# A change to a kernel

A Trainium2 kernel in Tile. Each change is traced through the code before it is run; then its result is given, and at the end why.

## The inputs

From the reference program:

~~~python
D_MODEL = 1024
BATCH = 1
SEQ = 256
DEPTH = 4
N_MIXERS = 3
HEAD_DIM = 64
RMS_EPS = 1e-6
NSA_HEADS = 16
NSA_GROUPS = 4
NSA_REP = NSA_HEADS // NSA_GROUPS
NSA_KV = NSA_GROUPS * HEAD_DIM
CMP_BLOCK = 32
CMP_STRIDE = 16
CMP_HIDDEN = 256
SLC_BLOCK = 64
SLC_TOPK = 16
WINDOW = 512
WIN_QBLOCK = 128
NSA_Q_CHUNK = 64
NSA_IN = NSA_HEADS * HEAD_DIM + 6 * NSA_KV + 3 * NSA_HEADS
NSA_SPLITS = [NSA_HEADS * HEAD_DIM + i * NSA_KV for i in range(7)]
MOBA_HEADS = 16
MOBA_BLOCK = 256
MOBA_TOPK = 3
MOBA_Q_CHUNK = 32
CONV_WIDTH = 3
D_FF = -(-8 * D_MODEL // (3 * 256)) * 256
kernel_name = "hybrid_nsa_moba_shortconv_trunk"
_drawn_inputs = setup_inputs
def setup_inputs(seed: int = 0) -> dict:
    key = jax.random.key(seed)
    ks = jax.random.split(key, 20)
    f32 = jnp.float32
    n_a = (DEPTH + 2) // 3
    n_b = (DEPTH + 1) // 3
    n_c = DEPTH // 3
    def w(k, shape, fan_in):
        return jax.random.normal(k, shape, f32) * (fan_in ** -0.5)
    def gain(k, shape):
        return 1.0 + 0.02 * jax.random.normal(k, shape, f32)
    return {
        "x": jax.random.normal(ks[0], (BATCH, SEQ, D_MODEL), f32),
        "norm_mix": gain(ks[1], (DEPTH, D_MODEL)),
        "norm_ffn": gain(ks[2], (DEPTH, D_MODEL)),
        "norm_final": gain(ks[3], (D_MODEL,)),
        "ffn_w_gate": w(ks[4], (DEPTH, D_MODEL, D_FF), D_MODEL),
        "ffn_w_up": w(ks[5], (DEPTH, D_MODEL, D_FF), D_MODEL),
        "ffn_w_down": w(ks[6], (DEPTH, D_FF, D_MODEL), D_FF),
        "nsa_w_in": w(ks[7], (n_a, D_MODEL, NSA_IN), D_MODEL),
        "nsa_w_out": w(ks[8], (n_a, NSA_HEADS * HEAD_DIM, D_MODEL), NSA_HEADS * HEAD_DIM),
        "nsa_cmp_pos_k": 0.1 * jax.random.normal(ks[9], (n_a, CMP_BLOCK, HEAD_DIM), f32),
        "nsa_cmp_pos_v": 0.1 * jax.random.normal(ks[10], (n_a, CMP_BLOCK, HEAD_DIM), f32),
        "nsa_cmp_k_w1": w(ks[11], (n_a, CMP_BLOCK * HEAD_DIM, CMP_HIDDEN), CMP_BLOCK * HEAD_DIM),
        "nsa_cmp_k_w2": w(ks[12], (n_a, CMP_HIDDEN, HEAD_DIM), CMP_HIDDEN),
        "nsa_cmp_v_w1": w(ks[13], (n_a, CMP_BLOCK * HEAD_DIM, CMP_HIDDEN), CMP_BLOCK * HEAD_DIM),
        "nsa_cmp_v_w2": w(ks[14], (n_a, CMP_HIDDEN, HEAD_DIM), CMP_HIDDEN),
        "moba_w_in": w(ks[15], (n_b, D_MODEL, 3 * MOBA_HEADS * HEAD_DIM), D_MODEL),
        "moba_w_out": w(ks[16], (n_b, MOBA_HEADS * HEAD_DIM, D_MODEL), MOBA_HEADS * HEAD_DIM),
        "conv_w_in": w(ks[17], (n_c, D_MODEL, 3 * D_MODEL), D_MODEL),
        "conv_w": w(ks[18], (n_c, CONV_WIDTH, D_MODEL), CONV_WIDTH),
        "conv_w_out": w(ks[19], (n_c, D_MODEL, D_MODEL), D_MODEL),
    }
def setup_inputs(seed=0):
    import zlib
    import numpy as np
    out = dict(_drawn_inputs(seed))
    spreads = {}
    factors = {'norm_final': 3.001, 'nsa_cmp_pos_k': 6.399}
    for name, (base, spread) in spreads.items():
        noise = np.random.default_rng([zlib.crc32(name.encode()), seed]).standard_normal(out[name].shape)
        drawn = base * np.exp(spread * noise) if base else spread * noise
        out[name] = __import__('jax').numpy.asarray(drawn.astype(out[name].dtype))
    for name, factor in factors.items():
        out[name] = (out[name] * factor).astype(out[name].dtype)
    return out
~~~

## The kernel

This version passes the check below.

~~~python
from contextlib import ExitStack
import numpy as np
import concourse.bass as bass
import concourse.tile as tile
from concourse import mybir
from concourse.masks import make_identity
F32 = mybir.dt.float32
F32R = mybir.dt.float32r
AF = mybir.ActivationFunctionType
OP = mybir.AluOpType
AX = mybir.AxisListType
PSUM = bass.MemoryType.PSUM
P = 128
D = 1024
S = 256
KT = D // P
NT = S // P
DFF = 2816
FT = DFF // P
DH = 64
EPS = 1e-6
QSCALE = 0.125
NEG = -3.0e38
PART = 8
LAYERS = range(4)
AHEAD = 5
RAW_BUFS = 4
W_BUFS = 5
PR_BUFS = 4
FF_BUFS = 24
ROW_BUFS = 7
PT_BUFS = 5
PS_BUFS = {"A": 4, "B": 3, "C": 1}
NSA_ORDER = ("A K0 q K3 F q F K1 F q F E G K2 q C c0 s D q s T t0 V q s T P q P s T P q T s "
             "c1 s P T t1 s P T s P T P T P").split()
MOBA_ORDER = ("V0 k k V1 q q k k s s q q T s k q s P T k T P q s P T q q P T k s T k s P s P T T P P").split()
LO = {"V": "vp", "q": "vp", "nsa_out": "p", "moba_out": "vvvp", "G": "vvp", "K": "vp", "A": "vp", "moba_q": "p", "moba_V": "vp", "moba_k": "vvvp"}
HI = {"q": "aav", "A": "aav", "G": "aav", "K": "av", "nsa_out": "a", "moba_out": "v", "moba_k": "avv", "moba_V": "aav", "moba_q": "avv", "V": "a"}
OUT_BANKS = "AAAB"
CMP_BANK = "B"
GELU = "vector"
CONE = "vector"
NPAIR = 8
NCMP = 15
TANH_C = 0.7978845608028654
class Kernel:
    def __init__(self, ctx, tc, ap):
        self.tc, self.nc, self.ap = tc, tc.nc, ap
        self.const = ctx.enter_context(tc.tile_pool(name="const", bufs=1))
        self.wp = ctx.enter_context(tc.tile_pool(name="wp", bufs=3))
        self.work = ctx.enter_context(tc.tile_pool(name="work", bufs=2))
        self.ps = ctx.enter_context(tc.tile_pool(name="ps", bufs=2, space=PSUM))
        self.pos = 0
        self.raw = {}
        self.parts = {}
        self.nblk = ap["w"].shape[0]
        self.names = [step for step, name, _, c in stream()
                      for _ in range(len(c) // P * (FT if name == "ffn_w_down" else 4 if step == "F" else KT))][::PART]
        self.n = 0
    def uid(self, s):
        self.n += 1
        return f"{s}_{self.n}"
    def sb(self, shape, tag, dt=F32, bufs=2):
        return self.work.tile(shape, dt, tag=tag, name=self.uid(tag), bufs=bufs)
    def ff(self, shape, dt=F32R):
        return self.work.tile(shape, dt, tag="ff", name=self.uid("ff"), bufs=FF_BUFS)
    def row(self):
        return self.sb([P, S], "row", bufs=ROW_BUFS)
    def bank(self, tag):
        return self.ps.tile([P, 512], F32, tag=tag, name=self.uid("ps" + tag), bufs=PS_BUFS[tag])
    def load_part(self, q, cut=1):
        t = self.wp.tile([P, PART * P], F32, tag="raw", name=f"raw{q}", bufs=RAW_BUFS)
        n = PART * P // cut
        for i in range(cut):
            self.nc.sync.dma_start(t[:, i * n:(i + 1) * n], self.ap["w"][q, :, i * n:(i + 1) * n])
        self.raw[q] = t
    def split_part(self, q):
        nc = self.nc
        if self.names[q] == "F":
            t = self.wp.tile([P, PART * P], F32, tag="whi", name=f"wf{q}", bufs=W_BUFS)
            nc.sync.dma_start(t, self.ap["w"][q])
            self.parts[q] = (t, t)
            return
        if q not in self.raw:
            self.load_part(q)
        src = self.raw.pop(q)
        hi = self.wp.tile([P, PART * P], F32R, tag="whi", name=f"whi{q}", bufs=W_BUFS)
        lo = self.wp.tile([P, PART * P], F32R, tag="wlo", name=f"wlo{q}", bufs=W_BUFS)
        lo_eng, hi_eng = (e.get(self.names[q], d) for e, d in ((LO, "v"), (HI, "a")))
        eng = {"p": nc.gpsimd, "v": nc.vector}[lo_eng[q % len(lo_eng)] if q >= 4 else "v"]
        copy = {"a": nc.scalar.copy, "v": nc.vector.tensor_copy}[hi_eng[q % len(hi_eng)] if q >= 4 else "a"]
        n = PART * P // (2 if q < 4 else 1)
        for o in range(0, PART * P, n):
            c = slice(o, o + n)
            copy(hi[:, c], src[:, c])
            eng.tensor_tensor(out=lo[:, c], in0=src[:, c], in1=hi[:, c].bitcast(F32), op=OP.subtract)
        self.parts[q] = (hi, lo)
    def take(self, n=1):
        q, o = divmod(self.pos, PART)
        assert o + n <= PART
        for x in range(q, min(q + AHEAD, self.nblk)):
            if x not in self.parts:
                self.split_part(x)
        self.pos += n
        hi, lo = self.parts[q]
        return hi[:, o * P:(o + n) * P], lo[:, o * P:(o + n) * P]
    def mm3(self, out, wt, act, first, last):
        mm = self.nc.tensor.matmul
        mm(out, wt[0], act[0], start=first, stop=False)
        mm(out, wt[0], act[1], start=False, stop=False)
        mm(out, wt[1], act[0], start=False, stop=last)
    def group_wide(self, outs, acts):
        mm = self.nc.tensor.matmul
        m, n = len(outs), len(acts)
        todo = [(k, o) for k in range(n) for o in range(m)]
        while todo:
            size = min(PART - self.pos % PART, len(todo))
            run = [(k, o, self.take()) for k, o in todo[:size]]
            todo = todo[size:]
            if not todo and self.sums is None:
                self.rms_sums()
            def high(of):
                for k, o, w in of:
                    mm(outs[o], w[0], acts[k].rearrange("p i s -> p (i s)"), start=(k == 0), stop=(k == n - 1))
            high(x for x in run if x[0] < n - 1)
            for k, o, w in run:
                mm(outs[o][:, :S], w[1], acts[k][:, 0, :], start=False, stop=False)
            high(x for x in run if x[0] == n - 1)
    def group(self, outs, acts):
        n = len(acts)
        for k, a in enumerate(acts):
            if k == n - 1 and self.sums is None:
                self.rms_sums()
            for o in outs:
                self.mm3(o, self.take(), (a[:, 0, :], a[:, 1, :]), k == 0, k == n - 1)
    def group_low_last(self, outs, acts):
        mm = self.nc.tensor.matmul
        tiles = [(a, i, self.take()) for a in acts for i in range(len(outs))]
        for n, (a, i, w) in enumerate(tiles):
            for part in range(2):
                mm(outs[i], w[0], a[:, part, :], start=(n < len(outs) and part == 0), stop=False)
        self.rms_sums()
        for n, (a, i, w) in enumerate(tiles):
            mm(outs[i], w[1], a[:, 0, :], start=False, stop=(n >= len(tiles) - len(outs)))
    def split(self, dst, src):
        self.nc.scalar.copy(dst[:, 0], src)
        self.nc.vector.tensor_tensor(out=dst[:, 1], in0=src, in1=dst[:, 0].bitcast(F32), op=OP.subtract)
    def prep(self, k, norm):
        nc = self.nc
        h = self.h[k]
        g = self.gain[:, norm, k:k + 1]
        if k == 0:
            self.at = [None] * KT
            self.scaled_rows = []
            self.ssq = None
        if norm < 8:
            a = self.work.tile([P, 2, S], F32R, tag="at", name=self.uid("at"), bufs=8)
            nc.vector.tensor_scalar(a[:, 0, :], h, g, None, op0=OP.mult)
            nc.vector.scalar_tensor_tensor(a[:, 1, :], h, g, a[:, 0, :].bitcast(F32), op0=OP.mult, op1=OP.subtract)
            self.at[k] = a
        else:
            hg = self.row()
            nc.vector.tensor_scalar(hg, h, g, None, op0=OP.mult)
            self.scaled_rows.append(hg)
        if k == 0:
            self.ssq = self.sb([P, S], "ssq", bufs=1)
            nc.scalar.activation(self.ssq, h, AF.Square)
            return
        sq = self.row()
        nc.scalar.activation(sq, h, AF.Square)
        if k < KT - 1:
            (nc.gpsimd if norm else nc.vector).tensor_tensor(out=self.ssq, in0=self.ssq, in1=sq, op=OP.add)
        else:
            self.sq = sq
    def turn_rows(self, k):
        if k == 0:
            self.turned = [[self.bank(c) for _ in range(NT)] for c in "AB"]
        for t in range(NT):
            c = slice(k % 4 * P, (k % 4 + 1) * P)
            self.nc.tensor.transpose(self.turned[k // 4][t][:, c], self.scaled_rows[k][:, t * P:(t + 1) * P],
                                     self.ident)
    def rms_sums(self):
        nc = self.nc
        pt = self.sums = self.bank("C" if self.norm == 8 else "B")
        for t in range(NT):
            c = slice(t * P, (t + 1) * P)
            nc.tensor.matmul(pt[:, t:t + 1], self.ssq[:, c], self.ones, start=True, stop=False)
            nc.tensor.matmul(pt[:, t:t + 1], self.sq[:, c], self.ones, start=False, stop=True)
    def rms_tokens(self):
        nc = self.nc
        v = self.sb([P, NT], "var")
        nc.vector.tensor_scalar(v, self.sums[:, :NT], 1.0 / D, EPS, op0=OP.mult, op1=OP.add)
        self.rstd = self.sb([P, NT], "rstd")
        nc.gpsimd.tensor_tensor(out=self.rstd, in0=v, in1=self.mhalf, op=OP.pow)
    def rms_rows(self):
        nc = self.nc
        pb = self.bank("B")
        for t in range(NT):
            nc.tensor.transpose(pb[:, t * P:(t + 1) * P], self.rstd[:, t:t + 1].to_broadcast([P, P]), self.ident)
        self.rb = self.sb([P, S], "rb", bufs=1)
        nc.vector.tensor_copy(self.rb, pb[:, :S])
    def begin(self, norm):
        self.norm, self.sums, self.rstd, self.rb = norm, None, None, None
        self.late = []
        return self.at
    def project(self, puts, at):
        ps = [self.bank("AABB"[i])[:, :S] for i in range(len(puts))]
        (self.group if self.pos else self.group_low_last)(ps, at)
        self.late += zip(puts, ps)
        if self.rstd is None:
            self.rms_tokens()
            return
        if self.rb is None:
            self.rms_rows()
        for put, p in self.late:
            put(p)
        self.late = []
    def out_proj(self, acts, norm):
        m = 0
        for n in (4, 1, 1, 1, 1):
            ps = [self.bank(OUT_BANKS[i]) for i in range(n)]
            self.group_wide(ps, acts)
            for i, p in enumerate(ps):
                h = self.h[m + i]
                self.nc.vector.tensor_tensor(out=h, in0=p[:, :S], in1=h, op=OP.add)
                self.nc.vector.tensor_tensor(out=h, in0=p[:, S:], in1=h, op=OP.add)
            for i in range(n):
                self.prep(m + i, norm)
            if norm == 8:
                for k in range(max(m - 4, 0), m + n - 4):
                    self.turn_rows(k)
            m += n
    def ffn(self, norm):
        nc, at = self.nc, self.begin(norm)
        mm = nc.tensor.matmul
        hs = []
        q = P // 4
        def hidden(banks, n):
            turned = self.sb([P, NT, n * P], "pt", bufs=PT_BUFS)
            for t, (pg, pu) in enumerate(banks):
                r = self.rstd[:, t:t + 1]
                sg, hf = (self.sb([P, n * P], "pr", bufs=PR_BUFS) for _ in range(2))
                nc.scalar.activation(sg, pg, AF.Silu, scale=r)
                nc.vector.scalar_tensor_tensor(hf, pu, r, sg, op0=OP.mult, op1=OP.mult)
                nc.vector.transpose(turned[:, t], hf)
            rows = self.sb([P, NT, 4, n * q], "pt", bufs=PT_BUFS)
            for a in range(4):
                for b in range(4):
                    nc.sync.dma_start(rows[b * q:(b + 1) * q, :, a], turned[a * q:(a + 1) * q, :, b * n * q:(b + 1) * n * q])
            r3 = rows.rearrange("p t a f -> p (t a) f")
            for c in range(n):
                h2 = self.ff([P, 2, S])
                d = h2.rearrange("p i (a j) -> p i a j", j=q)
                self.split(d, r3[:, :, c * q:(c + 1) * q])
                hs.append(h2)
        for g in range(0, FT, 4):
            n = min(4, FT - g)
            if n == 4:
                banks = [[self.bank(c) for c in row] for row in (("BB", "BC") if g % 8 else ("AA", "AA"))]
                outs = banks
            else:
                outs = [[self.bank("B")] for _ in range(NT)]
                banks = [(o[:, :S], o[:, S:]) for o, in outs]
            for k, a in enumerate(at):
                if k == KT - 1 and self.sums is None:
                    self.rms_sums()
                w = [self.take(4) for _ in outs[0]]
                for t in range(NT):
                    s = slice(t * P, (t + 1) * P)
                    for o, (hi, lo) in zip(outs[t], w):
                        mm(o, a[:, 0, s], hi, start=(k == 0), stop=False)
                        mm(o, a[:, 0, s], lo, start=False, stop=False)
                        mm(o, a[:, 1, s], hi, start=False, stop=(k == KT - 1))
            if self.rstd is None:
                self.rms_tokens()
            hidden(banks, n)
        self.out_proj(hs, norm + 1)
    def scaled(self, p):
        f = self.row()
        self.nc.vector.tensor_tensor(out=f, in0=p, in1=self.rb, op=OP.mult)
        return f
    def values(self, at, put):
        ws = [self.take(4) for _ in range(KT)]
        ps = [self.bank("A") for _ in range(NT)]
        mm = self.nc.tensor.matmul
        for k, a in enumerate(at):
            if k == KT - 1 and self.sums is None:
                self.rms_sums()
            for t, p in enumerate(ps):
                s = slice(t * P, (t + 1) * P)
                mm(p, a[:, 0, s], ws[k][0], start=(k == 0), stop=False)
                mm(p, a[:, 0, s], ws[k][1], start=False, stop=False)
                mm(p, a[:, 1, s], ws[k][0], start=False, stop=(k == KT - 1))
        if self.rstd is None:
            self.rms_tokens()
        for t, p in enumerate(ps):
            put(t, p)
    def softmax(self, cols, gates):
        nc = self.nc
        pr = self.sb([P, 3 * S], "pr", bufs=PR_BUFS)
        mn = self.sb([P, 4], "mn", bufs=3)
        den = self.sb([P, 4], "den", bufs=3)
        rc = self.sb([P, 4], "rc", bufs=3)
        for j, (src, c) in enumerate(cols):
            n = c.stop - c.start
            nc.vector.tensor_tensor_reduce(pr[:, c], src, self.mask[:, S - n:], -QSCALE, 3.0e38, OP.add, OP.min,
                                           mn[:, j:j + 1])
        for j, (src, c) in enumerate(cols):
            nc.scalar.activation(pr[:, c], pr[:, c], AF.Exp, bias=mn[:, j:j + 1],
                                 scale=-1.0, accum_out=den[:, j:j + 1])
        nc.vector.reciprocal(rc, den)
        for j, (src, c) in enumerate(cols):
            nc.gpsimd.tensor_scalar(pr[:, c], pr[:, c], rc[:, j:j + 1], gates[j], op0=OP.mult, op1=OP.mult)
        return pr
    def steps(self, order, does):
        n = {}
        for step in order:
            k = step[0]
            n[k] = int(step[1:]) if step[1:] else n.get(k, -1) + 1
            does[k](n[k])
    def put_keys(self, dst, p):
        nc = self.nc
        f = self.scaled(p)
        for i in range(2):
            r = slice(i * DH, (i + 1) * DH)
            nc.scalar.copy(dst[r, 0, i, :], f[r])
            nc.vector.tensor_tensor(out=dst[r, 1, i, :], in0=f[r], in1=dst[r, 0, i, :].bitcast(F32), op=OP.subtract)
    def pad_keys(self):
        for kt in self.keys:
            for a in range(2):
                self.nc.gpsimd.memset(kt[(1 - a) * DH:(2 - a) * DH, :, a, :].bitcast(F32), 0.0)
    def moba(self, norm):
        nc, at = self.nc, self.begin(norm)
        mm = nc.tensor.matmul
        v = [[], []]
        def put_values(t, p):
            r = self.rstd[:, t:t + 1]
            for c in range(2):
                x = self.ff([P, 2, S])
                src = p[:, c * S:(c + 1) * S]
                nc.scalar.activation(x[:, 0, :], src, AF.Identity, scale=r)
                nc.vector.scalar_tensor_tensor(x[:, 1, :], src, r, x[:, 0, :].bitcast(F32), op0=OP.mult,
                                               op1=OP.subtract)
                v[t].append(x)
        qs, outs, prs, pend = [], [], [], []
        def project_k(p):
            self.project([lambda x: self.put_keys(self.keys[p % 4], x)], at)
        def project_q(p):
            q = self.ff([P, 2, S])
            self.project([lambda x: self.split(q, self.scaled(x))], at)
            qs.append(q)
        def scores(p):
            q, kt = qs[p], self.keys[p % 4]
            s = []
            for t in range(NT):
                n = (t + 1) * P
                o = self.bank("A")[:, :2 * n].rearrange("p (a s) -> p a s", a=2)
                c = slice(t * P, (t + 1) * P)
                mm(o, q[:, 0, c], kt[:, 0, :, :n], start=True, stop=False)
                mm(o, q[:, 1, c], kt[:, 0, :, :n], start=False, stop=False)
                mm(o, q[:, 0, c], kt[:, 1, :, :n], start=False, stop=True)
                s.append(o)
            cols = [(s[t][:, i], slice((t + i) * S if t else i * P, (t + i + 1) * S if t else (i + 1) * P))
                    for t in range(NT) for i in range(2)]
            prs.append(self.softmax(cols, [1.0] * 4))
        def turn(p):
            pr = prs[p]
            b0, b1 = self.bank("B"), self.bank("B")
            for i in range(2):
                nc.tensor.transpose(b0[:, i * S:i * S + P], pr[:, i * P:(i + 1) * P], self.ident)
                o = (1 + i) * S
                nc.tensor.transpose(b0[:, i * S + P:(i + 1) * S], pr[:, o:o + P], self.ident)
                nc.tensor.transpose(b1[:, i * P:(i + 1) * P], pr[:, o + P:o + S], self.ident)
            t0 = self.sb([P, 2, 512], "pt", F32R, bufs=PT_BUFS)
            t1 = self.sb([P, 2, S], "pt", F32R, bufs=PT_BUFS)
            self.split(t0, b0)
            self.split(t1, b1[:, :S])
            pend.append((t0, t1))
        def weigh(p):
            t0, t1 = pend[p]
            o = self.bank("C")
            c = slice((p % 2) * P, (p % 2 + 1) * P)
            v0, v1 = ([v[t][p // 2][:, i, c] for i in range(2)] for t in range(2))
            self.mm3(o, v0, (t0[:, 0], t0[:, 1]), True, False)
            x = [t1[:, i].rearrange("p (a s) -> p a s", a=2) for i in range(2)]
            self.mm3(o.rearrange("p (a s) -> p a s", a=2)[:, :, P:], v1, x, False, True)
            d = self.ff([P, 2, S])
            for i in range(2):
                r = slice(i * DH, (i + 1) * DH)
                src = o[r, i * S:(i + 1) * S]
                nc.scalar.copy(d[r, 0, :], src)
                nc.vector.tensor_tensor(out=d[r, 1, :], in0=src, in1=d[r, 0, :].bitcast(F32), op=OP.subtract)
            outs.append(d)
        self.steps(MOBA_ORDER, {"V": lambda _: self.values(at, put_values), "k": project_k, "q": project_q,
                                "s": scores, "T": turn, "P": weigh})
        self.out_proj(outs, norm + 1)
    def nsa(self, j, norm):
        nc, at = self.nc, self.begin(norm)
        mm = nc.tensor.matmul
        w2 = self.sb([P, 2, 2, P], "w2", bufs=1)
        nc.sync.dma_start(w2, self.ap["w2"][j])
        pos = self.sb([P, 2, 16], "pos", bufs=1)
        nc.sync.dma_start(pos, self.ap["cpos"][j])
        xs = [self.sb([P, 656], "pt", bufs=PT_BUFS) for _ in range(2)]
        for a in range(2):
            nc.gpsimd.memset(xs[a][:, 512:], 0.0)
            x = xs[a][:, 512:640].rearrange("p (r c) -> p r c", c=16)
            for i in range(2):
                nc.vector.tensor_copy(x[:, :, i], pos[:, a, 8 * i:8 * i + 8])
        def put_raw(a, gp):
            def put(p):
                f = self.scaled(p)
                for i in range(2):
                    src = f[i * DH:(i + 1) * DH].rearrange("p (c r i) -> p i r c", i=2, r=8)
                    o = (2 * gp + i) * P
                    dst = xs[a][:, o:o + P].rearrange("p (r c) -> p r c", c=16)
                    nc.vector.tensor_copy(dst[:DH], src[:, 0])
                    nc.scalar.copy(dst[DH:], src[:, 1])
            return put
        def project_raw(_):
            self.project([put_raw(a, gp) for a in range(2) for gp in range(2)], at)
        def put_keys(b, gp):
            def put(p):
                f = self.scaled(p)
                for i in range(2):
                    kk = self.keys[2 * gp + i]
                    r, o = slice(i * DH, (i + 1) * DH), slice((1 - i) * DH, (2 - i) * DH)
                    nc.scalar.copy(kk[r, 0, b, :], f[r])
                    nc.scalar.copy(kk[o, 0, b, :], f[r])
                    for eng, d in ((nc.vector, r), (nc.gpsimd, o)):
                        eng.tensor_tensor(out=kk[d, 1, b, :], in0=f[r], in1=kk[r, 0, b, :].bitcast(F32),
                                          op=OP.subtract)
            return put
        gates = self.sb([P, NT, 48], "gates", bufs=1)
        def put_gates(p):
            f = self.scaled(p)
            pg = self.bank("B")
            for t in range(NT):
                nc.tensor.transpose(pg[:, t * P:(t + 1) * P], f[:, t * P:(t + 1) * P], self.ident)
            nc.scalar.activation(gates, pg[:, :S].rearrange("p (t c) -> p t c", t=NT)[:, :, 80:], AF.Exp, scale=-1.0)
            nc.vector.tensor_scalar(gates, gates, 1.0, None, op0=OP.add)
            nc.vector.reciprocal(gates, gates)
        qs = []
        def project_q(_):
            q = self.ff([P, 2, S])
            def put(p):
                f = self.scaled(p)
                for i in range(2):
                    r, o = slice(i * DH, (i + 1) * DH), slice((1 - i) * DH, (2 - i) * DH)
                    nc.scalar.copy(q[r, i, :], f[r])
                    nc.vector.tensor_tensor(out=q[o, i, :], in0=f[r], in1=q[r, i, :].bitcast(F32), op=OP.subtract)
            self.project([put], at)
            qs.append(q)
        hidden, vc, zk = [], [], self.zk
        pc = []
        def compress(n):
            if n == 0:
                pc.append(self.bank("B")[:, :320].rearrange("p (n c) -> p n c", n=4))
            for jj in range(4 * n, 4 * n + 4):
                w = self.take(4)[0]
                for i in range(4):
                    a, hf = divmod(i, 2)
                    x = xs[a]
                    src = bass.AP(tensor=x.tensor, offset=x.offset + jj % 8 * 16 + jj // 8,
                                  ap=[list(x.ap[0]), [P, 5], [1, 16]])
                    mm(pc[0][:, 2 * hf + a], w[:, i * P:(i + 1) * P], src, start=(jj == 0 and i == 0),
                       stop=(jj == 15), skip_group_check=True)
        def activate(_):
            eng = getattr(nc, GELU)
            p4 = pc[0]
            pb = self.sb([P, 4], "pb", bufs=1)
            nc.vector.tensor_copy(pb, p4[:, :, 64])
            x, ht = self.row(), self.row()
            x4 = x.rearrange("p (n c) -> p n c", n=4)
            nc.vector.tensor_tensor(out=x4, in0=p4[:, :, :64], in1=pb[:, :, None].to_broadcast([P, 4, DH]), op=OP.add)
            nc.scalar.activation(ht, x, AF.Square)
            eng.tensor_scalar(ht, ht, 0.044715, 1.0, op0=OP.mult, op1=OP.add)
            eng.tensor_tensor(out=ht, in0=ht, in1=x, op=OP.mult)
            nc.scalar.activation(ht, ht, AF.Tanh, scale=TANH_C)
            eng.tensor_scalar(ht, ht, 1.0, 0.5, op0=OP.add, op1=OP.mult)
            eng.tensor_tensor(out=x, in0=ht, in1=x, op=OP.mult)
            hidden.append(x.rearrange("p (i c) -> p i c", i=2))
        def compress_keys(_):
            gt = hidden[0]
            pk = self.bank("B")
            for i in range(2):
                mm(pk[:, :DH], w2[:, 0, i, :], gt[:, i, :DH], start=(i == 0), stop=(i == 1))
            src = pk[:, :DH].rearrange("p (g c) -> p g c", g=4)
            nc.scalar.copy(zk[:, :, 112:128], src)
            nc.vector.tensor_tensor(out=zk[:, :, 240:256], in0=src, in1=zk[:, :, 112:128].bitcast(F32), op=OP.subtract)
        def compress_values(_):
            gt = hidden[0]
            pv = self.bank("B")
            reps = []
            for g in range(4):
                rep = self.row().rearrange("p (i a c) -> p i a c", i=2, c=16)
                c = slice(DH + g * 16, DH + g * 16 + 16)
                nc.vector.tensor_copy(rep, gt[:, :, None, c].to_broadcast([P, 2, 8, 16]))
                reps.append(rep)
                x = self.ff([P, 4, P])
                nc.gpsimd.memset(x.bitcast(F32), 0.0)
                vc.append(x)
            for g in range(4):
                for i in range(2):
                    mm(pv[:, g * P:(g + 1) * P], reps[g][:, i].rearrange("p a c -> p (a c)"), w2[:, 1, i, :],
                       start=(i == 0), stop=(i == 1))
            for g in range(4):
                x, o = vc[g], g * P
                for r in range(4):
                    rows = slice(r * 32, (r + 1) * 32)
                    nc.scalar.copy(x[rows, r, :DH], pv[rows, o:o + DH])
                    nc.vector.tensor_tensor(out=x[rows, r, DH:], in0=pv[rows, o + DH:o + P],
                                            in1=x[rows, r, :DH].bitcast(F32), op=OP.subtract)
        ptc = self.sb([P, 4, S], "ptc", F32R, bufs=1)
        phs = []
        def compressed(gp):
            p = self.bank(CMP_BANK)
            for i in range(8):
                q = qs[4 * gp + i // 2][:, i % 2, :]
                for n, c in enumerate((112, 240)):
                    mm(p[:, :S], zk[:, 2 * gp + i // 4, c - 16 * i:c - 16 * i + P], q, start=(i == 0 and n == 0),
                       stop=(i == 7 and n == 1))
            sc = self.row()
            nc.scalar.copy(sc, p[:, :S])
            pq = self.bank(CMP_BANK)
            for t in range(NT):
                nc.tensor.transpose(pq[:, t * P:(t + 1) * P], sc[:, t * P:(t + 1) * P], self.ident)
            pc = self.row()
            p3 = pc.rearrange("p (h c) -> p h c", c=16)
            nc.vector.tensor_tensor(out=pc, in0=pq[:, :S], in1=self.cneg, op=OP.add)
            mx = self.sb([P, 16], "cmx")
            bc = mx[:, :, None].to_broadcast([P, 16, 16])
            nc.vector.tensor_reduce(out=mx, in_=p3, op=OP.max, axis=AX.X)
            nc.vector.tensor_tensor(out=p3, in0=p3, in1=bc, op=OP.subtract)
            nc.scalar.activation(pc, pc, AF.Exp, scale=QSCALE)
            getattr(nc, CONE).tensor_tensor(out=pc, in0=pc, in1=self.cone, op=OP.mult)
            nc.vector.tensor_reduce(out=mx, in_=p3, op=OP.add, axis=AX.X)
            nc.vector.tensor_scalar(mx, mx, 1e-30, None, op0=OP.max)
            nc.vector.reciprocal(mx, mx)
            m2 = mx.rearrange("p (t h) -> p t h", t=NT)
            nc.vector.tensor_tensor(out=m2, in0=m2, in1=gates[:, :, 8 * gp:8 * gp + 8], op=OP.mult)
            nc.vector.tensor_tensor(out=p3, in0=p3, in1=bc, op=OP.mult)
            ph = self.sb([P, 16, 2, 16], "ph", F32R, bufs=1)
            nc.scalar.copy(ph[:, :, 0, :], p3)
            nc.vector.tensor_tensor(out=ph[:, :, 1, :], in0=p3, in1=ph[:, :, 0, :].bitcast(F32), op=OP.subtract)
            phs.append(ph)
        def turn_compressed(gp):
            ph = phs[gp]
            pf = ph.bitcast(F32).rearrange("p (t g r) i c -> p t g (r i c)", t=NT, g=2)
            pt = self.bank(CMP_BANK)
            for g in range(2):
                for t in range(NT):
                    nc.tensor.transpose(pt[:, g * S + t * P:g * S + (t + 1) * P], pf[:, t, g, :], self.ident)
            nc.scalar.copy(ptc[:, 2 * gp:2 * gp + 2, :], pt.rearrange("p (g s) -> p g s", g=2))
        v = [[], []]
        def put_values(t, p):
            r = self.rstd[:, t:t + 1]
            for b in range(2):
                v[t].append([])
                for gp in range(2):
                    x = self.ff([P, 2, 3, DH])
                    o = b * S + gp * P
                    src = p[:, o:o + P].rearrange("p (g d) -> p g d", g=2)
                    nc.scalar.activation(x[:, :, 0::2, :], src[:, :, None, :].to_broadcast([P, 2, 2, DH]),
                                         AF.Identity, scale=r)
                    nc.vector.scalar_tensor_tensor(x[:, :, 1, :], src, r, x[:, :, 0, :].bitcast(F32), op0=OP.mult,
                                                   op1=OP.subtract)
                    v[t][b].append(x.rearrange("p g i d -> p g (i d)"))
        def scores(p):
            kk = self.keys[p // 2]
            s0 = self.bank("A").rearrange("p (i b s) -> p i b s", i=2, b=2)
            s1 = [self.bank("A").rearrange("p (b s) -> p b s", b=2) for _ in range(2)]
            for i in range(2):
                for n in range(2):
                    mm(s0[:, i], qs[p][:, i, :P], kk[:, n, :, :P], start=(n == 0), stop=(n == 1))
            for i in range(2):
                for n in range(2):
                    mm(s1[i], qs[p][:, i, P:], kk[:, n], start=(n == 0), stop=(n == 1))
            prs.append([])
            for i in range(2):
                cols = [(s0[:, i, b], slice(b * P, (b + 1) * P)) for b in range(2)]
                cols += [(s1[i][:, b], slice((1 + b) * S, (2 + b) * S)) for b in range(2)]
                h = 2 * p + i
                g = [gates[:, t, 16 * (b + 1) + h:16 * (b + 1) + h + 1] for t in range(2) for b in range(2)]
                prs[p].append(self.softmax(cols, g))
        prs, pend, outs = [], [], []
        def turn(p):
            b0, b1 = [self.bank("B") for _ in range(2)], self.bank("B")
            for i, pr in enumerate(prs[p]):
                for b in range(2):
                    c = (1 + b) * S
                    nc.tensor.transpose(b0[b][:, i * S:i * S + P], pr[:, b * P:(b + 1) * P], self.ident)
                    nc.tensor.transpose(b0[b][:, i * S + P:(i + 1) * S], pr[:, c:c + P], self.ident)
                    nc.tensor.transpose(b1[:, b * S + i * P:b * S + (i + 1) * P], pr[:, c + P:c + S], self.ident)
            t0 = []
            for b in range(2):
                x = self.sb([P, 2, 512], "pt", F32R, bufs=PT_BUFS)
                self.split(x, b0[b])
                t0.append(x)
            t1 = self.sb([P, 2, 512], "pt", F32R, bufs=PT_BUFS)
            self.split(t1, b1)
            pend.append((t0, t1))
        def weigh(p):
            g, (t0, t1) = p // 2, pend[p]
            o = self.bank("C")
            o3 = o.rearrange("p (i s) -> p i s", i=2)
            for b in range(2):
                for n in range(2):
                    c = slice(n * DH, n * DH + P)
                    mm(o, v[0][b][g // 2][:, g % 2, c], t0[b][:, n], start=(b == 0 and n == 0), stop=False)
            for b in range(2):
                for n in range(2):
                    c = slice(n * DH, n * DH + P)
                    x = t1[:, n, b * S:(b + 1) * S].rearrange("p (i s) -> p i s", i=2)
                    mm(o3[:, :, P:], v[1][b][g // 2][:, g % 2, c], x, start=False, stop=False)
            for i in range(2):
                mm(o3[:, i], vc[g][:, 2 * (p % 2) + i, :], ptc[:, g, :], start=False, stop=(i == 1))
            low = self.sb([P, 2, S], "gu")
            nc.scalar.copy(low[DH:], o3[DH:])
            f = self.row()
            for i in range(2):
                nc.vector.tensor_tensor(out=f[i * DH:(i + 1) * DH], in0=o3[:DH, i], in1=low[DH:, i], op=OP.add)
            d = self.ff([P, 2, S])
            self.split(d, f)
            outs.append(d)
        def project_keys(i):
            self.project([put_keys(i // 2, i % 2)], at)
        self.steps(NSA_ORDER, {
            "A": project_raw, "K": project_keys, "G": lambda _: self.project([put_gates], at),
            "F": compress, "E": activate, "C": compress_keys, "D": compress_values, "q": project_q,
            "c": compressed, "s": scores,
            "V": lambda _: self.values(at, put_values), "t": turn_compressed, "T": turn, "P": weigh})
        self.out_proj(outs, norm + 1)
    def conv(self, norm):
        nc, at = self.nc, self.begin(norm)
        outs = []
        def puts(c):
            cg, y = self.row(), self.row()
            zt = self.sb([P, 2 * S], "gu")
            nc.gpsimd.memset(zt[:, :2], 0.0)
            z = zt[:, 2:S + 2]
            def put_c(x):
                nc.vector.tensor_tensor(out=cg, in0=x, in1=self.rb, op=OP.mult)
                nc.gpsimd.tensor_tensor(out=cg, in0=cg, in1=self.rb, op=OP.mult)
            def put_u(x):
                nc.vector.tensor_tensor(out=z, in0=x, in1=cg, op=OP.mult)
                cw = self.cw
                nc.vector.tensor_scalar(y, z, cw[:, c, 2:3], None, op0=OP.mult)
                nc.vector.scalar_tensor_tensor(y, zt[:, 1:S + 1], cw[:, c, 1:2], y, op0=OP.mult, op1=OP.add)
                nc.vector.scalar_tensor_tensor(y, zt[:, 0:S], cw[:, c, 0:1], y, op0=OP.mult, op1=OP.add)
                nc.gpsimd.tensor_tensor(out=y, in0=y, in1=self.rb, op=OP.mult)
            def put_b(x):
                f = self.row()
                nc.vector.tensor_tensor(out=f, in0=x, in1=y, op=OP.mult)
                d = self.ff([P, 2, S])
                self.split(d, f)
                outs.append(d)
            return put_c, put_u, put_b
        for c in range(KT):
            if c == 0:
                self.project(puts(c), at)
            else:
                for put in puts(c):
                    self.project([put], at)
        self.out_proj(outs, norm + 1)
    def run(self):
        nc, const, ap = self.nc, self.const, self.ap
        self.gain = const.tile([P, 9, KT], F32, tag="gain", name="gain")
        nc.scalar.dma_start(self.gain, ap["gain"])
        self.h = []
        x = const.tile([P, KT, S], F32, tag="h", name="h")
        for k in range(KT):
            self.h.append(x[:, k, :])
        n = PART * P // 2
        for k in range(0, KT, 2):
            nc.sync.dma_start(x[:, k:k + 2, :], ap["xt"][:, k:k + 2, :])
            q = k // 4
            if k % 4 == 0:
                self.raw[q] = self.wp.tile([P, PART * P], F32, tag="raw", name=f"raw{q}", bufs=RAW_BUFS)
            c = slice(k % 4 // 2 * n, (k % 4 // 2 + 1) * n)
            nc.sync.dma_start(self.raw[q][:, c], ap["w"][q, :, c])
        for q in range(2, RAW_BUFS):
            self.load_part(q)
        def load(name, shape):
            t = const.tile(shape, F32, tag=name, name=name)
            nc.sync.dma_start(t, ap[name])
            return t
        self.mask = load("mask", [P, S])
        self.cneg = load("cneg", [P, S])
        self.cone = load("cone", [P, S])
        self.cw = load("cw", [P, KT, 3])
        self.ident = const.tile([P, P], F32, tag="ident", name="ident")
        make_identity(nc, self.ident)
        self.ones = const.tile([P, 1], F32, tag="ones", name="ones")
        nc.vector.memset(self.ones, 1.0)
        warm = const.tile([P, 1], F32, tag="warm", name="warm")
        nc.scalar.activation(warm, self.ones, AF.Exp)
        self.mhalf = const.tile([P, NT], F32, tag="mhalf", name="mhalf")
        nc.vector.memset(self.mhalf, -0.5)
        self.keys = [const.tile([P, 2, 2, S], F32R, tag=f"keys{i}", name=f"keys{i}") for i in range(4)]
        self.zk = const.tile([P, 4, 368], F32R, tag="zk", name="zk")
        nc.gpsimd.memset(self.zk.bitcast(F32), 0.0)
        for k in range(KT):
            self.prep(k, 0)
        for i in LAYERS:
            if i % 3 == 0:
                self.nsa(i // 3, 2 * i)
            elif i % 3 == 1:
                self.moba(2 * i)
            else:
                self.conv(2 * i)
            if i == 0:
                self.pad_keys()
            self.ffn(2 * i + 1)
        self.begin(8)
        for k in range(4, KT - 1):
            self.turn_rows(k)
        self.rms_sums()
        self.turn_rows(KT - 1)
        self.rms_tokens()
        for t in range(NT):
            for hf in range(2):
                o = self.ff([P, 512], F32)
                src, r = self.turned[hf][t], self.rstd[:, t:t + 1]
                if hf:
                    nc.scalar.activation(o, src, AF.Identity, scale=r)
                else:
                    nc.vector.tensor_scalar(o, src, r, None, op0=OP.mult)
                nc.sync.dma_start(ap["out"][t * P:(t + 1) * P, hf * 512:(hf + 1) * 512], o)
        assert self.pos == self.nblk * PART
def wide_tiles(w, cols):
    k, n = w.shape[0] // P, len(cols) // P
    return w[:, cols].reshape(k, P, n, P).transpose(0, 2, 1, 3).reshape(k * n, P, P)
def stream():
    r = lambda a, n: np.arange(a, a + n)
    out = lambda w, j, step: [(step, w, j, r(0, 512))] + [(step, w, j, r(m * P, P)) for m in range(4, KT)]
    s = []
    for i in LAYERS:
        j = i // 3
        n = {}
        if i % 3 == 0:
            for step in NSA_ORDER:
                k = step[0]
                n[k] = m = int(step[1:]) if step[1:] else n.get(k, -1) + 1
                cols = {"A": r(1024, 512), "K": r(1536 + m // 2 * 512 + m % 2 * P, P), "G": r(2480, P),
                        "V": np.concatenate([r(1792, 256), r(2304, 256)]), "q": r(m * P, P)}.get(k)
                if k == "F":
                    s.append((k, "nsa_cmp_w1", j, r(m * 512, 512)))
                elif cols is not None:
                    s.append((k, "nsa_w_in", j, cols))
            s += out("nsa_w_out", j, "nsa_out")
        elif i % 3 == 1:
            for step in MOBA_ORDER:
                k = step[0]
                n[k] = m = int(step[1:]) if step[1:] else n.get(k, -1) + 1
                cols = {"V": r(2048 + m * 512, 512), "k": r(1024 + m * P, P), "q": r(m * P, P)}.get(k)
                if cols is not None:
                    s.append(("moba_" + k, "moba_w_in", j, cols))
            s += out("moba_w_out", j, "moba_out")
        else:
            s.append(("conv", "conv_w_in", j, np.concatenate([r(b, P) for b in (1024, 2048, 0)])))
            for c in range(1, KT):
                s += [("conv", "conv_w_in", j, r(b + c * P, P)) for b in (1024, 2048, 0)]
            s += out("conv_w_out", j, "conv_out")
        for g in range(0, FT, 4):
            n = min(4, FT - g) * P
            s.append(("ffn", "ffn_gate_up", i, np.concatenate([r(g * P, n), r(DFF + g * P, n)])))
        s += out("ffn_w_down", i, "down")
    return s
def tiles(x):
    x = dict(x)
    x["ffn_gate_up"] = np.concatenate([x["ffn_w_gate"], x["ffn_w_up"]], axis=2)
    rows = [np.arange(g * P, min(g + 4, FT) * P).reshape(4, -1, P // 4).transpose(1, 0, 2).ravel()
            for g in range(0, FT, 4)]
    x["ffn_w_down"] = x["ffn_w_down"][:, np.concatenate(rows)]
    x["nsa_cmp_w1"] = np.concatenate([x["nsa_cmp_k_w1"], x["nsa_cmp_v_w1"]], axis=2)
    ts = []
    for step, name, j, c in stream():
        w = x[name][j]
        ts.append(wide_tiles(w[c], np.arange(512)) if step == "F" else wide_tiles(w, c))
    t = np.concatenate(ts)
    assert t.shape[0] % PART == 0
    return np.ascontiguousarray(t.reshape(-1, PART, P, P).transpose(0, 2, 1, 3)).reshape(-1, P, PART * P)
def layout(x):
    t = np.arange(S)
    own = np.where(np.arange(P)[:, None] >= np.arange(P)[None, :], 0.0, NEG)
    mask = np.concatenate([np.zeros((P, P)), own], axis=1).astype(np.float32)
    ends = np.arange(16) * 16 + 31
    ok = (ends[None, :] <= t[:, None]) & (np.arange(16) < NCMP)[None, :]
    ok = np.broadcast_to(ok.reshape(NT, P, 1, 16), (NT, P, 8, 16)).transpose(1, 0, 2, 3).reshape(P, S)
    gain = np.concatenate([np.stack([x["norm_mix"], x["norm_ffn"]], axis=1).reshape(8, D), x["norm_final"][None]])
    w2k = np.stack([x["nsa_cmp_k_w2"], x["nsa_cmp_k_w2"]], axis=2).reshape(2, 2, P, P)
    w2v = np.stack([x["nsa_cmp_v_w2"], x["nsa_cmp_v_w2"]], axis=2).reshape(2, 2, P, P)
    cpos = np.stack([x["nsa_cmp_pos_k"], x["nsa_cmp_pos_v"]], axis=1)
    return {
        "w": tiles(x),
        "xt": x["x"][0].T.reshape(KT, P, S).transpose(1, 0, 2),
        "gain": gain.reshape(9, KT, P).transpose(2, 0, 1),
        "mask": mask,
        "cneg": np.where(ok, 0.0, NEG).astype(np.float32),
        "cone": ok.astype(np.float32),
        "w2": np.stack([w2k, w2v], axis=1).transpose(0, 3, 1, 2, 4),
        "cpos": cpos.reshape(2, 2, 16, 2, DH).transpose(0, 3, 4, 1, 2).reshape(2, P, 2, 16),
        "cw": x["conv_w"][0].reshape(3, KT, P).transpose(2, 1, 0),
    }
def kernel(**inputs):
    import concourse.bacc as bacc
    from concourse.bass_utils import run_bass_kernel_spmd
    nc = bacc.Bacc("TRN2", target_bir_lowering=False, num_devices=1)
    arrays, ap = {}, {}
    for name, a in layout({k: np.asarray(v) for k, v in inputs.items()}).items():
        a = np.ascontiguousarray(a)
        arrays[f"in_{name}"] = a
        ap[name] = nc.dram_tensor(f"in_{name}", a.shape, mybir.dt.from_np(a.dtype), kind="ExternalInput").ap()
    ap["out"] = nc.dram_tensor("out", (S, D), F32, kind="ExternalOutput").ap()
    with tile.TileContext(nc) as tc, ExitStack() as ctx:
        Kernel(ctx, tc, ap).run()
    r = run_bass_kernel_spmd(nc, [arrays], core_ids=[0])
    return np.ascontiguousarray(r.results[0]["out"]).reshape(1, S, D)
~~~

## The check

Each version is built for the chip and then run in the instruction-level simulator with its race detector on. The run must end, and the outputs must be finite and agree with the reference within bounds. A version can fail by a data race, a semaphore race, a deadlock, NaN or inf, wrong values, a read of memory that it has not written, or a refusal by the build. The simulator fills memory that was never written with NaN and refuses most reads of bytes that still belong to an earlier tile. Tile gives a tile its slot at its first write; tiles of one tag take their slots in the order in which the code first writes them, while other ready work may be reordered; a deadlock over slots is found when the kernel is built.

## Change 1, to the kernel above

~~~diff
--- before.py
+++ after.py
@@ -27,6 +27,7 @@
 RAW_BUFS = 4
 W_BUFS = 5
 PR_BUFS = 4
+MOVES = 3
 FF_BUFS = 24
 ROW_BUFS = 7
 PT_BUFS = 5
@@ -53,6 +54,7 @@
         self.pos = 0
         self.raw = {}
         self.parts = {}
+        self.jobs = []
         self.nblk = ap["w"].shape[0]
         self.names = [step for step, name, _, c in stream()
                       for _ in range(len(c) // P * (FT if name == "ffn_w_down" else 4 if step == "F" else KT))][::PART]
@@ -72,7 +74,7 @@
         t = self.wp.tile([P, PART * P], F32, tag="raw", name=f"raw{q}", bufs=RAW_BUFS)
         n = PART * P // cut
         for i in range(cut):
-            self.nc.sync.dma_start(t[:, i * n:(i + 1) * n], self.ap["w"][q, :, i * n:(i + 1) * n])
+            self.load = self.nc.sync.dma_start(t[:, i * n:(i + 1) * n], self.ap["w"][q, :, i * n:(i + 1) * n])
         self.raw[q] = t
     def split_part(self, q):
         nc = self.nc
@@ -101,6 +103,8 @@
         for x in range(q, min(q + AHEAD, self.nblk)):
             if x not in self.parts:
                 self.split_part(x)
+        while self.jobs and self.jobs[0][0] <= q:
+            self.jobs.pop(0)[1]()
         self.pos += n
         hi, lo = self.parts[q]
         return hi[:, o * P:(o + n) * P], lo[:, o * P:(o + n) * P]
@@ -181,7 +185,7 @@
                                      self.ident)
     def rms_sums(self):
         nc = self.nc
-        pt = self.sums = self.bank("C" if self.norm == 8 else "B")
+        pt = self.sums = self.bank("C" if self.norm == 8 else "A" if self.norm % 2 else "B")
         for t in range(NT):
             c = slice(t * P, (t + 1) * P)
             nc.tensor.matmul(pt[:, t:t + 1], self.ssq[:, c], self.ones, start=True, stop=False)
@@ -235,6 +239,7 @@
         mm = nc.tensor.matmul
         hs = []
         q = P // 4
+        self.moved = 0
         def hidden(banks, n):
             turned = self.sb([P, NT, n * P], "pt", bufs=PT_BUFS)
             for t, (pg, pu) in enumerate(banks):
@@ -244,19 +249,30 @@
                 nc.vector.scalar_tensor_tensor(hf, pu, r, sg, op0=OP.mult, op1=OP.mult)
                 nc.vector.transpose(turned[:, t], hf)
             rows = self.sb([P, NT, 4, n * q], "pt", bufs=PT_BUFS)
-            for a in range(4):
-                for b in range(4):
-                    nc.sync.dma_start(rows[b * q:(b + 1) * q, :, a], turned[a * q:(a + 1) * q, :, b * n * q:(b + 1) * n * q])
-            r3 = rows.rearrange("p t a f -> p (t a) f")
-            for c in range(n):
-                h2 = self.ff([P, 2, S])
-                d = h2.rearrange("p i (a j) -> p i a j", j=q)
-                self.split(d, r3[:, :, c * q:(c + 1) * q])
-                hs.append(h2)
+            dst, ds = [self.ff([P, 2, S]) for _ in range(n)], []
+            hs.extend(dst)
+            def move(i):
+                def job():
+                    with self.tc.issue_after(self.load.ins):
+                        for x in range(i, min(i + MOVES, 16)):
+                            a, b = divmod(x, 4)
+                            nc.sync.dma_start(rows[b * q:(b + 1) * q, :, a],
+                                              turned[a * q:(a + 1) * q, :, b * n * q:(b + 1) * n * q])
+                return job
+            def split():
+                r3 = rows.rearrange("p t a f -> p (t a) f")
+                for c, h2 in enumerate(dst):
+                    self.split(h2.rearrange("p i (a j) -> p i a j", j=q), r3[:, :, c * q:(c + 1) * q])
+            part = max(self.pos // PART + 1, self.jobs[-1][0] + 1 if self.jobs else 0, self.moved)
+            for i in range(0, 16, MOVES):
+                self.jobs.append((part, move(i)))
+                part += 1
+            self.moved = part
+            self.jobs.append((part + 2, split))
         for g in range(0, FT, 4):
             n = min(4, FT - g)
             if n == 4:
-                banks = [[self.bank(c) for c in row] for row in (("BB", "BC") if g % 8 else ("AA", "AA"))]
+                banks = [[self.bank(c) for c in row] for row in (("AA", "AA") if g % 8 else ("BB", "BC"))]
                 outs = banks
             else:
                 outs = [[self.bank("B")] for _ in range(NT)]
~~~

### Trace

1. The diff, hunk by hunk.
- `MOVES = 3` and `self.jobs = []`: a deferred queue.
- `load_part` stores the last weight DMA in `self.load`.
- `take` pops jobs whose part is `<= q`, after the split-ahead and before `self.pos += n`.
- `rms_sums` takes tag "A" for odd norms; even norms keep "B" and norm 8 keeps "C".
- `ffn` sets `self.moved = 0`. `hidden` makes `dst` ("ff" tiles), appends them to `hs` at once, and queues the 16 row DMAs (three to a job) and the `split` that writes `dst`.
- The banks swap: g=0, 8, 16 get B B B C; g=4, 12 get four A.

2. Is `self.load` set before its first use? `run` calls `self.load_part(q)` for q=2,3 ahead of any `ffn`, and `load_part` assigns it. The local function `load` in `run` is a different name. The DMA and the moves both sit on `nc.sync`, so the NoSync edge points backwards to an instruction already traced. This one closes.

3. PSUM for g=0: three B, one C and the sums in one A. "A" has four slots, and the preceding `out_proj` has read its A banks into `h`. For g=4 the fourth A bank has to wait for the sums bank, whose last reader is `rms_tokens`, called before `hidden(0)`. That reader depends only on g=0's matmuls, so no cycle arises. For g=20 two B banks follow g=16's three; their release hangs on the activations of g=16, which are already emitted. Closed by the tag counts 4/3/1.

4. Part arithmetic of `ffn`. Every stream item before it is a multiple of 8 tiles (A 32, K 8, F 16, G 8, q 8, V 32, output 32 and 8), so `pos` is aligned. Let the ffn's first part be 0. A four-wide group has 8 k's with two `take(4)`, which is 64 tiles or 8 parts. Groups 0..4 therefore take parts 0-7, 8-15, 16-23, 24-31, 32-39. The last group (n=2) has one `take(4)` per k: 32 tiles, parts 40-43. The down projection begins at part 44.

5. Jobs per group: `range(0, 16, MOVES)` with 3 gives i = 0, 3, 6, 9, 12, 15, six jobs. The split is queued at `part + 2` after six increments, so it is at start + 8. The start is `max(self.pos // PART + 1, self.jobs[-1][0] + 1 if self.jobs else 0, self.moved)`.
- hidden 0, pos part 8, queue empty: start 9, moves 9-14, split 17.
- hidden 1, pos part 16, split 17 pending: start max(17, 18, 15) = 18, moves 18-23, split 26.
- hidden 2, pos part 24, split 26 pending: start 27, moves 27-32, split 35.
- hidden 3, pos part 32: start max(33, 36, 33) = 36, moves 36-41, split 44.
- hidden 4, pos part 40: start max(41, 45, 42) = 45, moves 45-50, split 53.
- hidden 5, pos part 44: start max(45, 54, 51) = 54, moves 54-59, split 62.
The cadence is nine parts per group against eight consumed, so the queue drifts later.

6. Do the splits come before the reads? `out_proj(hs, norm + 1)` starts with `group_wide` of four banks over 22 acts. `todo` is ordered k outer, o inner, and each run takes `min(PART - self.pos % PART, ...)` = 8 tiles, so two k's per part. Part 44 + i reads `acts[2i]` and `acts[2i+1]`.
- Parts 44-49 read hs[0..11], from groups 0-2, whose splits ran at 17, 26, 35.
- Part 50 reads hs[12], of group 3, whose split ran on the first `take` of part 44. Good.
- Part 52 (i=8) reads hs[16] and hs[17], of group 4. The split that writes them sits at 53, so `self.jobs[0][0] <= q` is 53 <= 52, false.

7. Could something else write hs[16] first? `dst` tiles are written only inside `split()`; `hs.extend(dst)` merely stores the handle. No flush of `self.jobs` stands between `hidden` and `out_proj`. Within part 52 the eight takes come first and then `high(...)` emits `mm(outs[o], w[0], acts[k]...)` with k=16. So the matmul is traced before any write of that tile, and Tile by itself draws no dependency of it on a write that comes later in program order. The same happens to hs[20], hs[21] at part 54: their split is at 62, and even their first move only at 54. This is not a timing matter: it occurs on every schedule, in the first layer's ffn.

8. Remaining places. "pt" order is turned0, rows0, turned1, rows1, ..., turned4, turned5 (hidden 5, pos part 44), rows4, rows5. Five slots hold them, since each rows tile leaves at its split and each turned tile at its last move. The order of writing causes no cycle by itself. Queue draining after part 62: the down projection has 176 tiles, parts 44-65, so all jobs do run, only late. The row DMAs read `turned` after `nc.vector.transpose` and cover 16 (a, b) pairs by `min(i + MOVES, 16)`; the last job moves one. DMA coverage is therefore complete.

9. Forecast. The certain fault is the matmul on hs[16] at part 52, one part ahead of the split at 53, and the larger one on hs[20] follows. The operand is an "ff" tile with no write before the read: its slot is not given, or holds bytes of an earlier tile. A read of memory never written is expected to be reported first, at build or in simulation. A refusal under another heading is the lesser possibility, and NaN the next.

Verdict before the run: it reads memory that it has not written, or goes out of bounds (chance of passing: 3 in 100).

### Result

The version read memory that it had not written, or went out of bounds.

~~~text
RuntimeError: Attempt to read data for sbuf tensor ff_370_3067 (id: 501) accessed memory that's potentially conflicting with
  - ff_144_1280 (line 68, 
~~~

## Trying a fix

Steps 5 to 7 already found this. Counting `uid` calls through layer 0 makes `ff_370` the first tile of `hidden` 4, hs[16]; line 68 is the return in `ff`, where the older `ff_144` is named. The message is cut. `MOVES = 3` sets the cadence.

~~~diff
--- before.py
+++ after.py
@@ -28,5 +28,5 @@
 W_BUFS = 5
 PR_BUFS = 4
-MOVES = 3
+MOVES = 4
 FF_BUFS = 24
 ROW_BUFS = 7
~~~

Four move jobs per group put the splits at parts 15, 23, 31, 39, 47 and 54. Group 4 is read from part 52 and group 5 at part 54, whose first `take` runs the split before its matmuls. The last margin is exactly zero parts. The pt tiles stay within five slots and all jobs drain. The remaining risk is a hidden fault in the new bank order or the issue edges. Chance of passing: 85 in 100.

The patched version passed the check.

The run confirms that no `ff` tile is read before its write and that the new bank order and issue edges pass the check; the patched version was not run on a chip. The patch cures the fault: each split is emitted before its readers. It gives up the finer spread, four row DMAs to a job in place of three. The last split still ties with part 54, and nothing flushes the queue before `self.out_proj(hs, norm + 1)`, so a smaller `MOVES` would bring the fault back.

## Why change 1 failed

The rule that decides the case comes from the check as stated above: most reads of bytes that still belong to an earlier tile are refused, and this matmul's read is one of them. In straight code like this, Tile by itself makes a read wait for its data only where the write is traced before it. Before the change, `hidden` emitted each `self.split` ahead of its `hs.append(h2)`, so no handle left it unwritten. A chip running this order would multiply stale bytes, by the code: harm (not run).

The trace in hindsight. The forecast was right. Step 6 decided it, and step 7 adds hs[20]; the steps that decide it hold. Step 3 is loose in two details. By data, `rms_tokens` needs not g=0's projections but the bank that the matmuls of `rms_sums` write from `self.ssq` and `self.sq`. The B banks of g=16 are released not by the activations alone, since `nc.vector.scalar_tensor_tensor` reads `pu`; it too is already emitted. The conclusion of no cycle stands. The result settles the doubt left in step 9 between a slot "not given" and one that "holds bytes of an earlier tile": the message names another `ff` tile as the conflict. Step 7's claim about dependencies rests on how Tile traces accesses, and the result agrees with it. The patched version has neither late split: 47 precedes 52, and the split at 54 is popped on that part's first `take`, before its matmuls.

To carry over. When writes are deferred into a queue drained by later progress, tabulate for every group the point at which each write is emitted against the first read of the handle already handed out. A start chained to the previous job's end drifts later whenever a group's jobs span more steps than the group itself consumes, so the last groups are the likeliest to be late.
